# A change to a kernel

A Trainium2 kernel in raw Bass. Each change is traced through the code before it is run; then its result is given, and at the end why.

## The inputs

From the reference program:

~~~python
D_MODEL = 1024
BATCH = 1
SEQ = 1024
DEPTH = 1
N_ATT_HEADS = 8
ATT_HEAD_DIM = 128
ATT_WIDTH = N_ATT_HEADS * ATT_HEAD_DIM
KV_RANK = 256
IDX_HEADS = 8
IDX_DIM = 64
TOPK_MAX = 256
Q_BLOCK = 128
SSM_EXPAND = 2
D_INNER = SSM_EXPAND * D_MODEL
SSM_HEAD_DIM = 64
N_SSM_HEADS = D_INNER // SSM_HEAD_DIM
N_SSM_GROUPS = 4
HEADS_PER_GROUP = N_SSM_HEADS // N_SSM_GROUPS
D_STATE = 128
CONV_WIDTH = 4
CONV_DIM = D_INNER + 2 * N_SSM_GROUPS * D_STATE
CHUNK = 128
D_FF = 4 * D_MODEL
N_MOD = 6
EPS = 1e-6
IN_SPLITS = (ATT_WIDTH, KV_RANK, IDX_HEADS * IDX_DIM, IDX_DIM, IDX_HEADS,
             D_INNER, CONV_DIM, N_SSM_HEADS, D_MODEL, D_MODEL)
D_IN_PROJ = ATT_WIDTH + KV_RANK + IDX_HEADS * IDX_DIM + IDX_DIM + IDX_HEADS + D_INNER + CONV_DIM + N_SSM_HEADS + 2 * D_MODEL
kernel_name = "hybrid_dsa_ssd_adaln_block"
_drawn_inputs = setup_inputs
def setup_inputs(seed: int = 0) -> dict:
    key = jax.random.key(seed)
    ks = jax.random.split(key, 24)
    L = DEPTH
    def nrm(k, shape, scale):
        return jax.random.normal(k, shape, jnp.float32) * scale
    dt_init = jnp.exp(jax.random.uniform(ks[12], (L, N_SSM_HEADS), jnp.float32,
                                         minval=math.log(1e-3), maxval=math.log(1e-1)))
    dt_bias = dt_init + jnp.log(-jnp.expm1(-dt_init))
    a_log = jnp.log(jax.random.uniform(ks[13], (L, N_SSM_HEADS), jnp.float32, minval=1.0, maxval=16.0))
    return {
        "x": nrm(ks[0], (BATCH, SEQ, D_MODEL), 1.0),
        "c": nrm(ks[1], (BATCH, D_MODEL), 1.0),
        "ada_w": nrm(ks[2], (L, D_MODEL, N_MOD * D_MODEL), D_MODEL ** -0.5),
        "ada_b": nrm(ks[3], (L, N_MOD * D_MODEL), 0.02),
        "norm_g": 1.0 + nrm(ks[4], (L, 4, D_MODEL), 0.05),
        "w_in": nrm(ks[5], (L, D_MODEL, D_IN_PROJ), D_MODEL ** -0.5),
        "kv_norm_g": 1.0 + nrm(ks[6], (L, KV_RANK), 0.05),
        "kidx_norm_g": 1.0 + nrm(ks[7], (L, IDX_DIM), 0.05),
        "w_uk": nrm(ks[8], (L, KV_RANK, N_ATT_HEADS, ATT_HEAD_DIM), KV_RANK ** -0.5),
        "w_uv": nrm(ks[9], (L, KV_RANK, N_ATT_HEADS, ATT_HEAD_DIM), KV_RANK ** -0.5),
        "conv_w": nrm(ks[10], (L, CONV_WIDTH, CONV_DIM), CONV_WIDTH ** -0.5),
        "conv_b": nrm(ks[11], (L, CONV_DIM), 0.02),
        "dt_bias": dt_bias,
        "a_log": a_log,
        "d_skip": 1.0 + nrm(ks[14], (L, N_SSM_HEADS), 0.1),
        "ssm_norm_g": 1.0 + nrm(ks[15], (L, D_INNER), 0.05),
        "w_o_att": nrm(ks[16], (L, ATT_WIDTH, D_MODEL), ATT_WIDTH ** -0.5),
        "w_o_ssd": nrm(ks[17], (L, D_INNER, D_MODEL), D_INNER ** -0.5),
        "w_out": nrm(ks[18], (L, D_MODEL, D_MODEL), D_MODEL ** -0.5),
        "w_up": nrm(ks[19], (L, D_MODEL, D_FF), D_MODEL ** -0.5),
        "w_down": nrm(ks[20], (L, D_FF, D_MODEL), D_FF ** -0.5),
    }
def setup_inputs(seed=0):
    import zlib
    import numpy as np
    out = dict(_drawn_inputs(seed))
    spreads = {}
    factors = {'kv_norm_g': 4.764,
     'kidx_norm_g': 6.945,
     'conv_b': 23.885,
     'd_skip': 24.314,
     'ssm_norm_g': 7.73}
    for name, (base, spread) in spreads.items():
        noise = np.random.default_rng([zlib.crc32(name.encode()), seed]).standard_normal(out[name].shape)
        drawn = base * np.exp(spread * noise) if base else spread * noise
        out[name] = __import__('jax').numpy.asarray(drawn.astype(out[name].dtype))
    for name, factor in factors.items():
        out[name] = (out[name] * factor).astype(out[name].dtype)
    return out
~~~

## The kernel

This version passes the check below. Parts that the changes do not touch are left out, as marked.

~~~python
from contextlib import ExitStack
import concourse.bass as bass
from concourse import mybir
P = 128
F32 = mybir.dt.float32
F32R = mybir.dt.float32r
BF16 = mybir.dt.bfloat16
ALU = mybir.AluOpType
ACT = mybir.ActivationFunctionType
AX_X = mybir.AxisListType.X
class Count:
    def __init__(self, engine, sem):
        self.engine, self.sem, self.n, self.turn, self.per = engine, sem, 0, None, 0
    def add(self, ins):
        ins.then_inc(self.sem, 1)
        self.n += 1
        return ins
    def value(self):
        return self.n if self.turn is None else self.n + self.turn * self.per
    def wait(self):
        self.engine.wait_ge(self.sem, self.value())
    def link(self, ins):
        self.add(ins)
        self.wait()
    def step(self):
        self.engine.sem_inc(self.sem, 1)
        self.n += 1
    def enter(self, turn, per):
        self.turn, self.per, self.base = turn, per, self.n
    def leave(self, turns):
        assert self.n - self.base == self.per, (self.n - self.base, self.per)
        self.turn = None
        self.n = self.base + turns * self.per
def hybrid_block(nc, x, c, ada_w, ada_b, norm_g, w_in, kv_norm_g, kidx_norm_g, w_uk, w_uv, conv_w, conv_b,
                 dt_bias, a_log, d_skip, ssm_norm_g, w_o_att, w_o_ssd, w_out, w_up, w_down, out):
    SEQ, D = x.shape[1], x.shape[2]
    R = kv_norm_g.shape[1]
    DI = kidx_norm_g.shape[1]
    NH, HD = w_uk.shape[2], w_uk.shape[3]
# ... lines 40 to 43 left out
    HI = 8
# ... lines 45 to 52 left out
    KT = D // P
    NT = SEQ // P
    HALF = SEQ // 2
    WC = 256
# ... lines 57 to 72 left out
    N_Q, N_UK, N_GS, N_SSM = 4, 8, 10, 14
# ... lines 74 to 79 left out
    def place(name, shape, dt, offset=None):
        size = 1
        for s in shape[1:]:
            size *= s
        size = (size * (2 if dt == BF16 else 4) + 31) // 32 * 32
        if offset is None:
            offset = at[0]
            at[0] += size
        assert offset + size <= 229344, (name, offset + size)
        return nc.alloc_sbuf_tensor_at(name, shape, dt, offset=offset)
# ... lines 90 to 97 left out
    ident = place("ident", [P, P], F32)
# ... lines 99 to 111 left out
    ki_row = place("ki_row", [P, DI], F32)
# ... lines 113 to 115 left out
    w_idx = place("w_idx", [P, NT, HI], F32)
    att_stat = place("att_stat", [P, 16 * 4], F32)
    top8 = [place(f"top8_{i}", [P, 8], F32) for i in range(2)]
    R2 = at[0]
    K = 1024
    rows_a = place("rows_a", [112, P], F32, R2)
    rows_b = place("rows_b", [112, P], F32, R2 + 512)
    h_tmp = [place(f"h_tmp{i}", [P, 512], F32, R2 + (16 + 2 * i) * K) for i in range(4)]
    sq0 = place("sq0", [P, D], F32, R2 + 44 * K)
    ada0 = place("ada0", [P, KT, 2 * D], F32, ACT_AT)
    mod_row = place("mod_row", [1, 4 * D], F32, R2 + 24 * K)
    q_idx = place("q_idx", [P, 4, SEQ], F32, R2)
    ckv_hi = place("ckv_hi", [P, 2, SEQ], F32R, R2 + 16 * K)
    ckv_lo = place("ckv_lo", [P, 2, SEQ], F32R, R2 + 24 * K)
# ... lines 130 to 136 stand in the diff
    ada_raw = [place(f"ada_raw{i}", [P, KT, WC], F32, R2 + (16 + 8 * i) * K) for i in range(2)]
    DT0 = R2 + 51 * K
    dta = place("dta", [P, NT, NS], F32, DT0)
    acum = place("acum", [P, NT, NS], F32, DT0 + K)
# ... lines 141 to 145 left out
    hq = [place(f"hq{i}", [P, SEQ], F32, R2 + (16 + 12 * i) * K) for i in range(2)]
    hk = [place(f"hk{i}", [P, SEQ], F32, R2 + (20 + 12 * i) * K) for i in range(2)]
    hv = [place(f"hv{i}", [P, NT, P], F32, R2 + (24 + 12 * i) * K) for i in range(2)]
    prob = [place(f"prob{i}", [P, SEQ], F32, (R2 + 40 * K, R2 + 44 * K, R1 + 8 * K, R1 + 12 * K)[i]) for i in range(4)]
    att_o = [place(f"att_o{i}", [P, 512], F32, R2 + (48 + 2 * i) * K) for i in range(2)]
    probT = [place(f"probT{i}", [P, (NT // 2, NT)[i], 512], F32, R1 + 16 * i * K) for i in range(2)]
    xs_tm = place("xs_tm", [P, NT, DG], F32, R1)
    zy = place("zy", [P, NT, DG], F32, R1 + 16 * K)
    PADW = SEQ + 8
    c_in = [place(f"c_in{i}", [P, PADW], F32, R2 + 4128 * i) for i in range(2)]
    o = R2 + 2 * 4128
    c_out = [place(f"c_out{i}", [P, SEQ], F32, o + 4 * K * i) for i in range(2)]
# ... lines 158 to 189 left out
    with ctx:
        ps = ctx.enter_context(nc.psum_tensor("ps", [P, 8, 512], F32))
        def sem(name):
            return ctx.enter_context(nc.semaphore(name))
# ... lines 194 to 214 left out
        h_ready = sem("h_ready")
        h_split = sem("h_split")
        kv_sq, kv_var, kv_root, kv_turned, kv_out, kv_out_split = (
# ... lines 218 to 223 stand in the diff
        ada2_used, mod_ready = sem("ada2_used"), sem("mod_ready")
        topk_step = sem("topk_step")
        head_in = [sem(f"head_in{i}") for i in range(2)]
        qk_done, masked, exp_done, p_ready = (sem(n) for n in ("qk_done", "masked", "exp_done", "p_ready"))
        pt_done, pt_out, pv_done, pv_out = (sem(n) for n in ("pt_done", "pt_out", "pv_done", "pv_out"))
        att_stored = [sem(f"att_stored{i}") for i in range(2)]
# ... lines 230 to 247 left out
        up_out, u_squared, u_split, down_done, down_out = (sem(n) for n in ("up_out", "u_squared", "u_split", "down_done", "down_out"))
        block = ctx.enter_context(nc.Block())
        def key_chunks(b):
# ... lines 251 to 261 stand in the diff
            def load(n, src, dst=None, turn=None, per=0):
                s = n % 2
                if n >= 2 or turn is not None:
# ... lines 265 to 274 left out
            sp.dma_start(small_w[:, :, 0:DI + HI], cols(w, C_KI, DI + HI)).then_inc(raw_in[1], 16)
            sp.dma_start(small_w[:, :, DI + HI:NSM], cols(w, C_DT, NS)).then_inc(raw_in[1], 16)
            load(2, cols(w, C_QI))
            load(3, cols(w, C_QI + WC))
            with sp.Fori(0, 2) as i:
# ... lines 280 to 287 left out
            sp.wait_ge(unit_done, 2 * NH)
# ... lines 289 to 296 left out
            def load_head(h, p):
                def one(t):
                    return t[bass.ds(h, 1)].rearrange("a p s -> p (a s)")
                sp.dma_start(hq[p][:, :], one(q_d)).then_inc(head_in[p], 16)
                sp.dma_start(hk[p][:, :], one(k_d)).then_inc(head_in[p], 16)
                sp.dma_start(hv[p][:, :, :], v_d[:, bass.ds(h * P, P)].rearrange("(t p) d -> p t d", p=P)).then_inc(head_in[p], 16)
# ... lines 303 to 305 left out
            with sp.Fori(1, NH // 2) as i:
                for p in range(2):
                    sp.wait_ge(pv_done, 4 * i + (2 * p - 2))
                    load_head(i * 2 + p, p)
            with sp.Fori(0, NG) as g:
# ... lines 311 to 315 left out
                sp.wait_ge(w_split[0], g * 3 + N_SSM // 2)
# ... lines 317 to 371 left out
        def _(pool):
            nc.gpsimd.memset(ones[:, :], 1.0).then_inc(const_made, 1)
            nc.gpsimd.memset(ident[:, :], 0.0).then_inc(const_made, 1)
# ... lines 375 to 386 left out
            nc.gpsimd.tensor_copy(ident_bf[:, :], ident[:, :]).then_inc(const_made, 1)
            def split(n, width=KT * WC, turn=None, per=2, landed=16):
                s, v = n % 2, n // 2
                if turn is not None:
                    v = turn * (per // 2) + v
                pool.wait_ge(raw_in[s], v * 16 + (landed + (16 if n >= 2 and s == 1 else 0)))
                if n >= 2:
                    pool.wait_ge(w_used[s], v)
                pool.sem_inc(pool_own, 1)
                src, hi, lo = raw[s][:, 0:width], w_hi[s][:, 0:width], w_lo[s][:, 0:width]
                nc.gpsimd.tensor_copy(hi, src).then_inc(hi_made, 1)
                pool.wait_ge(hi_made, n + 1 if turn is None else turn * per + (n + 1))
# ... lines 399 to 405 stand in the diff
                pool.wait_ge(c_cols_in, g * 16 + 16)
                for j in range(6):
                    split(N_SSM + j, turn=g, per=6)
# ... lines 409 to 411 left out
                for k in range(NT):
                    if k >= 2:
                        pool.wait_ge(mix_done, g * NT + (k - 1))
                    pool.sem_inc(pool_own, 1)
                    xs_k = xs_tm[:, k, :].rearrange("p (h d) -> p h d", h=HG)
                    nc.gpsimd.tensor_tensor(xdt[k % 2][:, :, :], xs_k, heads(dt, k), ALU.mult).then_inc(xs_dt, 1)
                    pool.wait_ge(xs_dt, g * NT + (k + 1))
                    pool.sem_inc(pool_own, 1)
                    nc.gpsimd.tensor_tensor(xde[k % 2][:, :, :], xdt[k % 2][:, :, :], heads(dte, k), ALU.mult).then_inc(xs_dte, 1)
                    nc.gpsimd.tensor_tensor(xs_k, xs_k, spread(skip_row[:, bass.ds(g * HG, HG)], PD), ALU.mult).then_inc(xs_skip, 1)
            with pool.Fori(0, (N_ALL - N_O) // 2) as i:
                split(N_O, turn=i)
                split(N_O + 1, turn=i)
            pool.wait_ge(pool_own, N_ALL + NG * NT * 2)
        @block.tensor
        def _(pe):
# ... lines 428 to 431 left out
            def mm(o, a, b, start=False, stop=False):
                return nc.tensor.matmul(o, a, b, start=start, stop=stop)
# ... lines 434 to 477 left out
            nc.tensor.transpose(ps[:, 1, 0:112], rows_b[:, :], ident[0:112, 0:112]).then_inc(vec_turned, 1)
# ... lines 479 to 505 left out
            for g in range(2):
                for t in range(4):
                    last = nc.tensor.transpose(ps[:, g, t * P:(t + 1) * P], kidx_tm[:, 4 * g + t, :], ident[:, :])
            for r in range(2):
                for g in range(2):
                    for t in range(4):
                        last = nc.tensor.transpose(ps[:, 2 + 2 * r + g, t * P:(t + 1) * P],
                                                   ckv_tm[:, 4 * g + t, r * P:(r + 1) * P], ident[:, :])
            last.then_inc(kv_turned, 1)
            meet(pe, 3)
            i = 0
            for b in range(NT):
                for k0 in range(0, (b + 1) * P, 512):
                    n = min(512, (b + 1) * P - k0)
# ... lines 520 to 527 stand in the diff
            def fm_unit_blocks(n, u, turns):
                with pe.Fori(0, turns) as i:
                    for j in range(2):
                        first = u + 2 * j
                        pe.wait_ge(unit_out, i * 4 + (first - 2) if first >= 2 else i * 4)
                        fm_block(n + j, (first % 4) // 2, extra=i).then_inc(w_used[(n + j) % 2], 1)
# ... lines 534 to 542 left out
            for h in range(NH):
                pe.wait_ge(unit_out, u - 3)
                for q in range(2):
                    o = ps[:, 2 * (u % 4) + q, :]
                    r = slice(q * 512, q * 512 + 512)
# ... lines 548 to 555 left out
            for t in range(NT):
                pe.wait_ge(unit_out, u - 3)
                for q in range(2):
                    last = tm_token(N_UK + 1, t, ps[:, 2 * (u % 4) + q, :], 512, (ckv_hi, ckv_lo), 2, q * 512, NH * HD)
# ... lines 560 to 565 left out
            with pe.Fori(0, 8) as i:
                for s in range(2):
                    pe.wait_ge(ada2_in[s], i * 16 + 16)
                    for k in range(KT):
                        last = mm(ps[0:1, bass.ds(i, 1), s * WC:s * WC + WC], c_act[:, k:k + 1], ada_raw[s][:, k, :],
                                  start=(k == 0), stop=(k == KT - 1))
                    last.then_inc(ada2_used, 1)
            pe.wait_ge(row_out, 2)
            for m in range(4 * KT):
# ... lines 575 to 594 stand in the diff
                        pe.wait_ge(pt_out, i * 24 + 12 * p + (4, 12)[half])
                        if g >= 2:
                            pe.wait_ge(pv_out, i * 4 + (g - 1))
# ... lines 598 to 617 stand in the diff
            mm(ps[:, 0, 0:NT * NS], tri[:, :], dta[:, :, :].rearrange(flat), start=True, stop=True)
            mm(ps[:, 1, 0:NT * NS], ones[:, :], dta[:, :, :].rearrange(flat), start=True, stop=True).then_inc(acum_done, 1)
            meet(pe, 7)
            with pe.Fori(0, NG) as g:
                def turn_tile(r, src):
# ... lines 623 to 625 left out
                    for t in range(NT):
                        last = nc.tensor.transpose(ps[:, 2 * (r % 2) + t // 4, (t % 4) * P:(t % 4 + 1) * P],
                                                   src[:, t * P:(t + 1) * P], ident[:, :])
                    last.then_inc(tile_turned, 1)
                def z_block(j):
                    n = N_SSM + 3 + j
# ... lines 632 to 639 left out
                fm_block(N_SSM, 0, extra=g * 3).then_inc(w_used[0], 1)
                fm_block(N_SSM + 1, 1, extra=g * 3).then_inc(w_used[1], 1)
                pe.wait_ge(conv_in, g * 6 + 2)
                fm_block(N_SSM + 2, 0, extra=g * 3).then_inc(w_used[0], 1)
# ... lines 644 to 687 left out
                fm_block(N_SSM + 5, 0, extra=g * 3).then_inc(w_used[1], 1)
# ... lines 689 to 700 left out
            def out_block(n, j, o, turn=None):
# ... lines 702 to 707 left out
                used = (lambda k, ins: ins.then_inc(act_used, 1)) if j == 3 else None
# ... lines 709 to 766 left out
        def _(act):
            A = Count(act, act_own)
            def norm_stats(j, src, wait, sq):
                for t in range(NT):
                    wait(t)
                    ins = nc.scalar.activation(sq[:, :], src[:, t, :], ACT.Square, accum_out=stat[:, 16 * j + t:16 * j + t + 1])
                    A.link(ins)
                act.sem_inc(squares, 1)
# ... lines 775 to 800 left out
            A.link(nc.scalar.copy(vec_b[:, :], ps[:, 1, 0:112]))
# ... lines 802 to 804 left out
            nc.scalar.copy(mod_row[0:1, 0:2 * D].rearrange("p (a b) -> p a b", a=4), ps[0:1, 0:4, :]).then_inc(row_out, 1)
            act.wait_ge(mod0_done, 2)
            nc.scalar.copy(mod[:, 0:16], ps[:, 4, 0:16]).then_inc(c_ready, 1)
# ... lines 808 to 810 left out
            for t in range(NT):
                A.link(nc.scalar.activation(sq0[:, 0:R], ps[:, t, 0:R], ACT.Square, accum_out=stat[:, 64 + t:65 + t]))
                A.link(nc.scalar.activation(sq0[:, 0:DI], ps[:, t, R:R + DI], ACT.Square, accum_out=stat[:, 72 + t:73 + t]))
            act.sem_inc(kv_sq, 1)
# ... lines 815 to 817 left out
            for b in range(2):
                act.wait_ge(w_used[b], 2)
                for m in range(2):
# ... lines 821 to 827 stand in the diff
            meet(act, 3)
            i = 0
            for b in range(NT):
                for k0 in range(0, (b + 1) * P, 512):
                    n = min(512, (b + 1) * P - k0)
                    for h in range(HI):
                        act.wait_ge(logit_done, i + 1)
                        if i >= 4:
                            act.wait_ge(relu_used, i - 3)
                        nc.scalar.activation(relu_buf[:, i % 4, 0:n], ps[:, i % 4, 0:n], ACT.Relu).then_inc(relu_done, 1)
# ... lines 838 to 847 left out
            def fm_units(n, u, func, dst, turns):
                with act.Fori(0, turns) as i:
                    for j in range(4):
# ... lines 851 to 856 stand in the diff
                unit(j, ACT.Copy, q_d[j])
            for u in range(8, 24):
                act.wait_ge(unit_done, u - 7)
# ... lines 860 to 862 left out
            for b in range(4):
                act.wait_ge(spilled[b], 16 * 8)
            nc.scalar.copy(mod_row[0:1, :].rearrange("p (a b) -> p a b", a=8), ps[0:1, :, :]).then_inc(row_out, 1)
# ... lines 866 to 878 stand in the diff
                                             bias=att_stat[:, st + 1:st + 2],
                                             accum_out=att_stat[:, st + 2:st + 3]).then_inc(exp_done, 1)
# ... lines 881 to 893 stand in the diff
                        for k0 in range(0, b + 1, 4):
                            m = min(4, b + 1 - k0)
                            act.wait_ge(pt_done, i * 24 + (turns + 1))
                            if g >= 2:
                                act.wait_ge(pv_done, i * 4 + (g - 1))
# ... lines 899 to 906 stand in the diff
            nc.scalar.activation(ea[:, :, :], acum[:, :, :], ACT.Exp, scale=-1.0).then_inc(dt_exp, 1)
            nc.scalar.activation(alog_row[:, :], alog_row[:, :], ACT.Exp).then_inc(dt_exp, 1)
            act.wait_ge(dt_plus, 1)
# ... lines 910 to 917 left out
            with act.Fori(0, NG) as g:
                A.enter(g, 1)
                def evac(T):
                    if T >= 2:
                        act.wait_ge(conv_done, g * 6 + (T - 1))
                    nc.scalar.copy(c_in[T % 2][:, TAPS - 1:TAPS - 1 + SEQ].rearrange("p (a b) -> p a b", a=2),
# ... lines 924 to 935 left out
                def tile_evac(r):
                    act.wait_ge(tile_turned, g * 5 + (r + 1))
                    dst = b_tm[:, :, :] if r == 0 else xs_tm[:, :, (r - 1) * P:r * P]
                    nc.scalar.copy(dst, ps[:, 2 * (r % 2):2 * (r % 2) + 2, :].rearrange("p a (b f) -> p (a b) f", f=P)).then_inc(tile_out, 1)
                act.wait_ge(w_used[0], g * 3 + (N_SSM // 2 + 1))
# ... lines 941 to 944 left out
                act.wait_ge(w_used[1], g * 3 + (N_SSM // 2 + 1))
# ... lines 946 to 949 left out
                act.wait_ge(w_used[0], g * 3 + (N_SSM // 2 + 2))
# ... lines 951 to 966 left out
                for k in range(NT):
# ... lines 968 to 970 left out
                    nc.scalar.copy(cb_sb[:, :], ps[:, 7, 0:P]).then_inc(cb_out, 1)
                    if k >= 2:
                        act.wait_ge(mix_done, g * NT + (k - 1))
                    for h in range(HG):
                        ins = nc.scalar.activation(decay[k % 2][:, h, :], ps[:, h // 4, (h % 4) * P:(h % 4 + 1) * P], ACT.Exp,
                                                   bias=acum[:, k, bass.ds(g * HG + h, 1)])
                    ins.then_inc(decay_done, 1)
# ... lines 978 to 983 left out
                act.wait_ge(w_used[1], g * 3 + (N_SSM // 2 + 3))
# ... lines 985 to 987 left out
                for m in range(2):
                    act.wait_ge(ga_out, g * 2 + (m + 1))
                    act.dma_start(gate_d[bass.ds(g * 2 + m, 1)].rearrange("a p s -> p (a s)"),
                                  c_in[m][:, TAPS - 1:TAPS - 1 + SEQ]).then_inc(ga_stored[m], 16)
# ... lines 992 to 1012 left out
            for k in range(KT):
                act.wait_ge(act_in[k % 2], 16 * (k // 2 + 1))
                nc.scalar.copy(a_hi[:, k, :], act_raw[k % 2][:, :]).then_inc(hi_copied, 1)
# ... lines 1016 to 1018 left out
            with act.Fori(0, 2) as i:
# ... lines 1020 to 1022 left out
                for k in range(KT):
                    act.wait_ge(act_used, i * 8 + (k + 1))
                    act.wait_ge(act_in[k % 2], i * 64 + (64 + 16 * (k // 2 + 1)))
                    nc.scalar.copy(a_hi[:, k, :], act_raw[k % 2][:, :]).then_inc(hi_copied, 1)
# ... lines 1027 to 1030 left out
            for k in range(KT):
                nc.scalar.copy(a_hi[:, k, :], acc[:, k, :]).then_inc(hi_copied, 1)
# ... lines 1033 to 1037 left out
            for j in range(4):
                for t in range(NT):
                    act.wait_ge(merge_done, 8 * j + t + 1)
                    nc.scalar.copy(x_tm[:, t, j * WC:(j + 1) * WC], ps[:, t, 0:WC]).then_inc(merge_out, 1)
# ... lines 1042 to 1065 left out
        def _(dve):
            V = Count(dve, dve_own)
            ve = nc.vector
            def norm_roots(j):
# ... lines 1070 to 1072 left out
                ve.tensor_scalar(st, st, 1.0 / D, EPS, ALU.mult, ALU.add).then_inc(vars_ready, 1)
# ... lines 1074 to 1076 left out
            def norm_scale(j):
                rs = norm_roots(j)
                for t in range(NT):
                    ve.tensor_scalar(x_tm[:, t, :], x_tm[:, t, :], rs[:, t:t + 1], None, ALU.mult).then_inc(normed, 1)
# ... lines 1081 to 1090 left out
            V.link(ve.tensor_tensor(mod[:, 0:16], mod[:, 0:16], vec_a[:, 0:16], ALU.add))
            V.link(ve.tensor_scalar(gain[:, 0:KT], mod[:, 8:16], 1.0, None, ALU.add))
            ve.tensor_tensor(gain[:, 0:KT], gain[:, 0:KT], vec_a[:, 56:64], ALU.mult).then_inc(gain_ready, 1)
# ... lines 1094 to 1097 left out
            V.link(ve.tensor_scalar(stat[:, 64:72], stat[:, 64:72], 1.0 / R, EPS, ALU.mult, ALU.add))
            ve.tensor_scalar(stat[:, 72:80], stat[:, 72:80], 1.0 / DI, EPS, ALU.mult, ALU.add).then_inc(kv_var, 1)
            dve.wait_ge(kv_root, 1)
            V.link(ve.reciprocal(stat[:, 80:96], stat[:, 64:80]))
            for t in range(NT):
                ve.scalar_tensor_tensor(ckv_tm[:, t, :], ps[:, t, 0:R], stat[:, 80 + t:81 + t], kv_row[:, :],
                                        ALU.mult, ALU.mult)
                for half in range(2):
                    ve.scalar_tensor_tensor(kidx_tm[:, t, half * DI:half * DI + DI], ps[:, t, R:R + DI],
                                            stat[:, 88 + t:89 + t], ki_row[:, :], ALU.mult, ALU.mult)
# ... lines 1108 to 1135 stand in the diff
                if b:
                    V.link(ve.memset(bias_bf[:, b, 0:b * P], 0.0))
# ... lines 1138 to 1143 stand in the diff
                    ve.tensor_tensor(d, d, future[:, :], ALU.add).then_inc(topk_step, 1)
                done += 2
                with dve.Fori(0, ROUNDS) as i:
                    V.enter(i, 4)
# ... lines 1148 to 1155 left out
                    V.leave(ROUNDS)
                done += 4 * ROUNDS
                dve.wait_ge(topk_step, done)
                for j, b in enumerate((b0, b0 + 1)):
                    V.link(ve.tensor_scalar(bias_bf[:, b, 0:(b + 1) * P], pair[j], TAKEN, NEG, ALU.not_equal, ALU.mult))
            dve.wait_ge(mod_ready, 1)
            V.link(ve.tensor_tensor(mod[:, 16:48], mod[:, 16:48], vec_a[:, 16:48], ALU.add))
            V.link(ve.tensor_scalar(gain[:, KT:2 * KT], mod[:, 32:40], 1.0, None, ALU.add))
            V.link(ve.tensor_tensor(gain[:, KT:2 * KT], gain[:, KT:2 * KT], vec_a[:, 72:80], ALU.mult))
# ... lines 1165 to 1175 stand in the diff
                        dve.wait_ge(qk_done, i * STEPS + (t + 1))
                        s = ps[:, 2 * (t % 2):2 * (t % 2) + 2, :].rearrange("p a b -> p (a b)")[:, 0:n]
                        V.step()
                        V.link(ve.tensor_tensor_reduce(out=prob[t % 4][:, 0:n], in0=s, in1=bias_bf[:, b, 0:n], scale=1.0,
                                                       scalar=TAKEN, op0=ALU.add, op1=ALU.max,
# ... lines 1181 to 1194 stand in the diff
                return row[:, :].rearrange("p (o h) -> p o h", o=1).broadcast_to(rows8)
            V.link(ve.tensor_tensor(dt[:, :, :], dt[:, :, :], every_chunk(dtb_row), ALU.add))
            ve.scalar_tensor_tensor(acum[:, :, :], dt[:, :, :], -1.0, dt[:, :, :], ALU.mult, ALU.max).then_inc(dt_abs, 1)
            dve.wait_ge(dt_exp, 2)
            ve.tensor_scalar(dte[:, :, :], ea[:, :, :], 1.0, None, ALU.add).then_inc(dt_plus, 1)
# ... lines 1200 to 1202 left out
            V.link(ve.tensor_tensor(dec[:, :, :], dec[:, :, :], dta[:, :, :], ALU.add))
            V.link(ve.scalar_tensor_tensor(dte[:, :, :], dte[:, :, :], -1.0, dta[:, :, :], ALU.add, ALU.add))
            V.link(ve.reciprocal(dte[:, :, :], dte[:, :, :]))
            V.link(ve.tensor_tensor(dec[:, :, :], dec[:, :, :], dte[:, :, :], ALU.mult))
            V.link(ve.tensor_tensor(dec[:, :, :], dec[:, :, :], ea[:, :, :], ALU.mult))
            V.link(ve.scalar_tensor_tensor(dt[:, :, :], dt[:, :, :], 0.0, dec[:, :, :], ALU.max, ALU.add))
            V.link(ve.tensor_scalar(alog_row[:, :], alog_row[:, :], -1.0, None, ALU.mult))
            ve.tensor_tensor(dta[:, :, :], dt[:, :, :], every_chunk(alog_row), ALU.mult).then_inc(dta_ready, 1)
            dve.wait_ge(aend_out, 3)
            V.link(ve.tensor_tensor(dte[:, :, :].rearrange("p c h -> p (c h)"), ps[:, 1, 0:NT * NS],
                                    acum[:, :, :].rearrange("p c h -> p (c h)"), ALU.add))
            dve.sem_inc(dte_ready, 1)
# ... lines 1215 to 1217 left out
            with dve.Fori(0, NG) as g:
                V.enter(g, 6 * (TAPS - 1) + 4 * NT - 2)
                ve.tensor_copy(dta_g[:, :, :], dta[:, :, bass.ds(g * HG, HG)]).then_inc(dtag_ready, 1)
                for T in range(6):
# ... lines 1222 to 1225 left out
                    for j in range(TAPS):
# ... lines 1227 to 1233 left out
                        else:
                            ve.scalar_tensor_tensor(o, src, wj, o, ALU.mult, ALU.add).then_inc(conv_done, 1)
# ... lines 1236 to 1240 left out
                def mix_in(k):
                    dve.wait_ge(decay_done, g * NT + (k + 1))
                    ve.tensor_tensor(decay[k % 2][:, :, :], decay[k % 2][:, :, :],
                                     cb_sb[:, :].rearrange("p (o l) -> p o l", o=1).broadcast_to([P, HG, P]), ALU.mult).then_inc(mix_ready, 1)
# ... lines 1245 to 1247 left out
                for k in range(NT):
# ... lines 1249 to 1253 left out
                    elif k < NT - 1:
                        V.link(ve.tensor_tensor(state[:, :, :], state[:, :, :], spread(heads(dec, k), PD), ALU.mult))
                        ve.tensor_tensor(state[:, :, :], state[:, :, :], bank(6), ALU.add).then_inc(state_ready, 1)
# ... lines 1257 to 1265 left out
                    ve.tensor_tensor(z, z, y, ALU.mult).then_inc(y_ready, 1)
                dve.wait_ge(gn_squares, g * NT + NT)
                ve.tensor_scalar(stat[:, 96:104], stat[:, 96:104], 1.0 / DG, EPS, ALU.mult, ALU.add).then_inc(gn_var, 1)
                dve.wait_ge(gn_root, g + 1)
                V.link(ve.reciprocal(stat[:, 104:112], stat[:, 96:104]))
                for k in range(NT):
                    ve.tensor_scalar(zy[:, k, :], zy[:, k, :], stat[:, 104 + k:105 + k], None, ALU.mult).then_inc(gn_ready, 1)
# ... lines 1273 to 1276 left out
            def act_lo(first, src=None):
                for k in range(KT):
                    dve.wait_ge(hi_copied, first + (k + 1))
                    raw_k = act_raw[k % 2][:, :] if src is None else src[:, k, :]
                    ve.tensor_tensor(a_lo[:, k, :], raw_k, a_hi[:, k, :].bitcast(F32), ALU.subtract).then_inc(act_split, 1)
            def gate_block(n, j, turn):
                dve.wait_ge(w_used[n % 2], turn * 2 + (n // 2 + 1))
                dve.wait_ge(gates_in[j % 2], turn * 32 + 16 * (j // 2 + 1))
                for b in range(4):
                    m, q = divmod(b, 2)
                    r = slice(q * 512, q * 512 + 512)
                    ve.tensor_tensor(gated[b % 2][:, :], ps[:, 4 * (j % 2) + b, :], gates[j % 2][:, m, r], ALU.mult).then_inc(gate_used, 1)
# ... lines 1289 to 1301 left out
            for i in range(2 * KT):
                if i >= 2:
                    dve.wait_ge(diag_used, i - 1)
                ve.tensor_scalar(diag[i % 2][:, :], ident[:, :], gate_cols[:, i:i + 1], None, ALU.mult).then_inc(diag_made, 1)
# ... lines 1306 to 1308 left out
            for t in range(NT):
                V.link(ve.scalar_tensor_tensor(x_tm[:, t, :], x_tm[:, t, :], rs[:, t:t + 1], row[0][:, :], ALU.mult, ALU.mult))
                dve.wait_ge(res_in[t % 4], 16 * (t // 4 + 1))
                ve.tensor_tensor(x_tm[:, t, :], x_tm[:, t, :], x_in[t % 4][:, :], ALU.add).then_inc(x1_made, 1)
# ... lines 1313 to 1324 left out
            def add_down(c, t, first=False):
# ... lines 1326 to 1328 left out
                ve.tensor_tensor(x_tm[:, t, :].rearrange("p (a b) -> p a b", a=2), x_tm[:, t, :].rearrange("p (a b) -> p a b", a=2),
                                 ps[:, 4 + 2 * (t % 2):6 + 2 * (t % 2), :], ALU.add).then_inc(down_out, 1)
# ... lines 1331 to 1350 left out
            for t in range(NT):
                V.link(ve.scalar_tensor_tensor(x_tm[:, t, :], x_tm[:, t, :], rs[:, t:t + 1], row[1][:, :], ALU.mult, ALU.mult))
                dve.wait_ge(res_in[t % 4], 16 * (t // 4 + 3))
                ve.tensor_tensor(x_tm[:, t, :], x_tm[:, t, :], x_in[t % 4][:, :], ALU.add).then_inc(out_made, 1)
# ... lines 1355 to 1374 left out
~~~

## The check

Each version is built for the chip and then run in the instruction-level simulator with its race detector on. The run must end, and the outputs must be finite and agree with the reference within bounds. A version can fail by a data race, a semaphore race, a deadlock, NaN or inf, wrong values, a read of memory that it has not written, or a refusal by the build. The simulator fills memory that was never written with NaN and refuses most reads of bytes that still belong to an earlier tile.

## Change 1, to the kernel above

~~~diff
--- before.py
+++ after.py
@@ -130,7 +130,7 @@
     ckv_tm = place("ckv_tm", [P, NT, R], F32, R2 + 32 * K)
     kidx_tm = place("kidx_tm", [P, NT, P], F32, R2 + 40 * K)
     relu_buf = place("relu_buf", [P, 4, 512], F32, R2 + 40 * K)
-    k_idx = place("k_idx", [P, SEQ], F32, R2 + 48 * K)
+    k_idx_half = [place(f"k_idx_half{i}", [P, SEQ], F32, R2 + (48 + 4 * i) * K) for i in range(2)]
     score = place("score", [P, NT, SEQ], F32, R1)
     bias_bf = place("bias_bf", [P, NT, SEQ], BF16, R2)
     spill = [place(f"spill{i}", [P, SEQ], F32, R2 + (32 + 4 * i) * K) for i in range(4)]
@@ -218,6 +218,7 @@
             sem(n) for n in ("kv_sq", "kv_var", "kv_root", "kv_turned", "kv_out", "kv_out_split"))
         qi_out = sem("qi_out")
         logit_done, relu_done, relu_used = sem("logit_done"), sem("relu_done"), sem("relu_used")
+        weighted = sem("weighted")
         unit_done, unit_out = sem("unit_done"), sem("unit_out")
         spilled = [sem(f"spilled{i}") for i in range(4)]
         ada2_in = [sem(f"ada2_in{i}") for i in range(2)]
@@ -251,11 +252,25 @@
             return [(k0, min(512, (b + 1) * P - k0)) for k0 in range(0, (b + 1) * P, 512)]
         def spread(ap, n):
             return ap.rearrange("p (h o) -> p h o", o=1).broadcast_to([P, HG, n])
+        SCORED = NT - 1
+        def scores(e, b0, b1, first, add):
+            i = HI * sum(len(key_chunks(b)) for b in range(b0))
+            for b in range(b0, b1):
+                for k0, n in key_chunks(b):
+                    s = score[:, b, k0:k0 + n]
+                    for h in range(HI):
+                        e.wait_ge(relu_done, i + 1)
+                        if i:
+                            e.wait_ge(relu_used, i)
+                        weigh = add if h else first
+                        weigh(s, relu_buf[:, i % 4, 0:n], w_idx[:, b, h:h + 1]).then_inc(relu_used, 1)
+                        i += 1
         def meet(e, i):
             e.drain().then_inc(met, 1)
             e.wait_ge(met, 3 * (i + 1))
         def cols(w, c0, n=WC):
             return w[:, bass.ds(c0, n)].rearrange("(k p) c -> p k c", p=P)
+        STEPS = 2 * NT
         W3 = "p (k c) -> p k c"
         @block.sync
         def _(sp):
@@ -399,7 +414,15 @@
                 nc.gpsimd.tensor_tensor(lo, src, hi.bitcast(F32), ALU.subtract).then_inc(w_split[s], 1)
             split(0)
             split(1, width=KT * NSM, landed=32)
-            with pool.Fori(0, (N_SSM - 2) // 2) as i:
+            with pool.Fori(0, 2) as i:
+                split(2, turn=i)
+                split(3, turn=i)
+            weights = Count(pool, weighted)
+            def weigh_add(s, r, w):
+                weights.link(nc.gpsimd.tensor_scalar(r, r, w, None, ALU.mult))
+                return nc.gpsimd.tensor_tensor(s, s, r, ALU.add)
+            scores(pool, SCORED, NT, lambda s, r, w: nc.gpsimd.tensor_scalar(s, r, w, None, ALU.mult), weigh_add)
+            with pool.Fori(2, (N_SSM - 2) // 2) as i:
                 split(2, turn=i)
                 split(3, turn=i)
             with pool.Fori(0, NG) as g:
@@ -520,8 +543,7 @@
                     for h in range(HI):
                         if i >= 4:
                             pe.wait_ge(relu_done, i - 3)
-                        o = DI * (h % 2)
-                        mm(ps[:, i % 4, 0:n], q_idx[o:o + DI, h // 2, b * P:(b + 1) * P], k_idx[o:o + DI, k0:k0 + n],
+                        mm(ps[:, i % 4, 0:n], q_idx[:, h // 2, b * P:(b + 1) * P], k_idx_half[h % 2][:, k0:k0 + n],
                            start=True, stop=True).then_inc(logit_done, 1)
                         i += 1
             meet(pe, 4)
@@ -575,20 +597,18 @@
                 last = mm(ps[:, 0, m:m + 1], mod_row[0:1, m * P:(m + 1) * P], ones[0:1, 0:1], start=True, stop=True)
             last.then_inc(mod0_done, 1)
             meet(pe, 5)
-            STEPS = 2 * NT
-            with pe.Fori(0, NH // 2) as i:
-                turns = 0
-                for t in range(STEPS + 3):
-                    if t < STEPS:
-                        p, b = divmod(t, NT)
+            def attend(i, positions, turns, last=False):
+                for t in positions:
+                    if t < STEPS or not last:
+                        p, b = t // NT % 2, t % NT
                         if b == 0:
-                            pe.wait_ge(head_in[p], i * 48 + 48)
+                            pe.wait_ge(head_in[p], i * 48 + 48 * (1 + t // STEPS))
                         if t >= 2:
                             pe.wait_ge(masked, i * STEPS + (t - 1))
                         for j, (k0, n) in enumerate(key_chunks(b)):
-                            last = mm(ps[:, 2 * (t % 2) + j, 0:n], hq[p][:, b * P:(b + 1) * P], hk[p][:, k0:k0 + n],
-                                      start=True, stop=True)
-                        last.then_inc(qk_done, 1)
+                            ins = mm(ps[:, 2 * (t % 2) + j, 0:n], hq[p][:, b * P:(b + 1) * P], hk[p][:, k0:k0 + n],
+                                     start=True, stop=True)
+                        ins.then_inc(qk_done, 1)
                     if t >= 6 and (t - 3) % 4 == 3:
                         g = (t - 3) // 4
                         p, half = divmod(g, 2)
@@ -598,20 +618,24 @@
                         nk = 4 * half + 4
                         for k in range(nk):
                             q0 = max(0, k - 4 * half) * P
-                            last = mm(ps[:, 6 + g % 2, q0:512], hv[p][:, k, :], probT[g % 2][:, k, q0:512],
-                                      start=(k == 0), stop=(k == nk - 1))
-                        last.then_inc(pv_done, 1)
-                    if 2 <= t <= STEPS + 1:
+                            ins = mm(ps[:, 6 + g % 2, q0:512], hv[p][:, k, :], probT[g % 2][:, k, q0:512],
+                                     start=(k == 0), stop=(k == nk - 1))
+                        ins.then_inc(pv_done, 1)
+                    if t >= 2 and (t < STEPS + 2 or not last):
                         b = (t - 2) % NT
                         pe.wait_ge(p_ready, i * STEPS + (t - 1))
                         for k in range(b + 1):
                             if k % 4 == 0 and turns >= 2:
                                 pe.wait_ge(pt_out, i * 24 + (turns - 1))
-                            last = nc.tensor.transpose(ps[:, 4 + turns % 2, (k % 4) * P:(k % 4 + 1) * P],
-                                                       prob[(t - 2) % 4][:, k * P:(k + 1) * P], ident[:, :])
+                            ins = nc.tensor.transpose(ps[:, 4 + turns % 2, (k % 4) * P:(k % 4 + 1) * P],
+                                                      prob[(t - 2) % 4][:, k * P:(k + 1) * P], ident[:, :])
                             if k % 4 == 3 or k == b:
-                                last.then_inc(pt_done, 1)
+                                ins.then_inc(pt_done, 1)
                                 turns += 1
+            attend(0, range(3), 0)
+            with pe.Fori(0, NH // 2 - 1) as i:
+                attend(i, range(3, STEPS + 3), 1)
+            attend(NH // 2 - 1, range(3, STEPS + 3), 1, last=True)
             meet(pe, 6)
             pe.wait_ge(dta_ready, 1)
             flat = "p c h -> p (c h)"
@@ -821,7 +845,9 @@
                     nc.scalar.copy(q_idx[:, 2 * b + m, :].rearrange("p (a b) -> p a b", a=2),
                                    ps[:, 4 * b + 2 * m:4 * b + 2 * m + 2, :]).then_inc(qi_out, 1)
             act.wait_ge(kv_turned, 1)
-            nc.scalar.copy(k_idx[:, :].rearrange("p (a b) -> p a b", a=2), ps[:, 0:2, :])
+            for i in range(2):
+                half = slice(DI * i, DI * i + DI)
+                nc.scalar.copy(k_idx_half[i][half, :].rearrange("p (a b) -> p a b", a=2), ps[half, 0:2, :])
             for r in range(2):
                 nc.scalar.copy(sq0[:, :].rearrange("p (a b) -> p a b", a=2), ps[:, 2 + 2 * r:4 + 2 * r, :]).then_inc(kv_out, 1)
                 act.wait_ge(kv_out_split, r + 1)
@@ -851,6 +877,7 @@
                         if j % 2 == 0:
                             act.wait_ge(w_used[(n + j // 2) % 2], (n + j // 2) // 2 + 1 + i)
                         unit(u + j, func, dst(i, j), turn=i, per=4)
+            act.wait_ge(relu_used, HI * sum(len(key_chunks(b)) for b in range(NT)))
             for j in range(8):
                 if j % 2 == 0:
                     act.wait_ge(w_used[(j // 2) % 2], 3 + j // 4)
@@ -866,13 +893,10 @@
             act.wait_ge(mod0_done, 3)
             nc.scalar.copy(mod[:, 16:48], ps[:, 0, 0:32]).then_inc(mod_ready, 1)
             meet(act, 5)
-            STEPS = 2 * NT
-            with act.Fori(0, NH // 2) as i:
-                turns = 0
-                for t in range(STEPS + 3):
-                    if t < STEPS:
-                        b = t % NT
-                        n = (b + 1) * P
+            def attend(i, positions, turns, last=False):
+                for t in positions:
+                    if t < STEPS or not last:
+                        n = (t % NT + 1) * P
                         act.wait_ge(masked, i * STEPS + (t + 1))
                         st = 4 * (t % 4)
                         nc.scalar.activation(prob[t % 4][:, 0:n], prob[t % 4][:, 0:n], ACT.Exp, scale=SCALE,
@@ -881,13 +905,12 @@
                     if t >= 6 and (t - 3) % 4 == 3:
                         g = (t - 3) // 4
                         act.wait_ge(pv_done, i * 4 + (g + 1))
-                        if g >= 2:
-                            act.wait_ge(att_stored[g % 2], i * 32 + 16)
+                        act.wait_ge(att_stored[g % 2], i * 32 + 16 * (g // 2 + 1))
                         nc.scalar.copy(att_o[g % 2][:, :], ps[:, 6 + g % 2, :]).then_inc(pv_out, 1)
                         act.wait_ge(pv_out, i * 4 + (g + 1))
                         dst = acts_d[bass.ds(i * 2 + g // 2, 1)].rearrange("a p s -> p (a s)")
                         act.dma_start(dst[:, (g % 2) * 512:(g % 2) * 512 + 512], att_o[g % 2][:, :]).then_inc(att_stored[g % 2], 16)
-                    if 2 <= t <= STEPS + 1:
+                    if t >= 2 and (t < STEPS + 2 or not last):
                         b = (t - 2) % NT
                         g = (t - 2) // 4
                         q0 = (b % 4) * P
@@ -899,8 +922,14 @@
                             nc.scalar.copy(probT[g % 2][:, k0:k0 + m, q0:q0 + P],
                                            ps[:, 4 + turns % 2, 0:m * P].rearrange("p (k q) -> p k q", k=m)).then_inc(pt_out, 1)
                             turns += 1
-                for p in range(2):
-                    act.wait_ge(att_stored[p], i * 32 + 32)
+            for p in range(2):
+                act.sem_inc(att_stored[p], 16)
+            attend(0, range(3), 0)
+            with act.Fori(0, NH // 2 - 1) as i:
+                attend(i, range(3, STEPS + 3), 1)
+            attend(NH // 2 - 1, range(3, STEPS + 3), 1, last=True)
+            for p in range(2):
+                act.wait_ge(att_stored[p], 16 * (NH + 1))
             meet(act, 6)
             flat = "p c h -> p (c h)"
             act.wait_ge(dt_abs, 1)
@@ -1108,28 +1137,16 @@
                 ve.tensor_scalar(w_idx[:, t, :], ps[:, t, R + DI:R + DI + HI], HI ** -0.5, None, ALU.mult)
                 ve.tensor_copy(dt[:, t, :], ps[:, t, R + DI + HI:R + NSM])
             meet(dve, 2)
+            for i in range(2):
+                V.link(ve.memset(k_idx_half[1 - i][DI * i:DI * i + DI, :], 0.0))
             for r in range(2):
                 dve.wait_ge(kv_out, r + 1)
                 V.link(ve.tensor_copy(ckv_hi[:, r, :], sq0[:, :]))
                 V.link(ve.tensor_tensor(ckv_lo[:, r, :], sq0[:, :], ckv_hi[:, r, :].bitcast(F32), ALU.subtract))
                 dve.sem_inc(kv_out_split, 1)
             meet(dve, 3)
-            i = 0
-            for b in range(NT):
-                for k0 in range(0, (b + 1) * P, 512):
-                    n = min(512, (b + 1) * P - k0)
-                    s = score[:, b, k0:k0 + n]
-                    for h in range(HI):
-                        dve.wait_ge(relu_done, i + 1)
-                        r = relu_buf[:, i % 4, 0:n]
-                        w = w_idx[:, b, h:h + 1]
-                        if h:
-                            dve.wait_ge(relu_used, i)
-                            ins = ve.scalar_tensor_tensor(s, r, w, s, ALU.mult, ALU.add)
-                        else:
-                            ins = ve.tensor_scalar(s, r, w, None, ALU.mult)
-                        ins.then_inc(relu_used, 1)
-                        i += 1
+            scores(dve, 0, SCORED, lambda s, r, w: ve.tensor_scalar(s, r, w, None, ALU.mult),
+                   lambda s, r, w: ve.scalar_tensor_tensor(s, r, w, s, ALU.mult, ALU.add))
             meet(dve, 4)
             ROUNDS = TOPK // 8
             for b in range(2):
@@ -1138,6 +1155,8 @@
                 V.link(ve.tensor_copy(bias_bf[:, b, b * P:(b + 1) * P], future[:, :]))
             done = 0
             for b0 in range(2, NT, 2):
+                if b0 == SCORED:
+                    dve.wait_ge(relu_used, HI * sum(len(key_chunks(b)) for b in range(NT)))
                 pair = [score[:, b, 0:(b + 1) * P] for b in (b0, b0 + 1)]
                 for j, b in enumerate((b0, b0 + 1)):
                     d = score[:, b, b * P:(b + 1) * P]
@@ -1165,11 +1184,9 @@
             V.link(ve.tensor_tensor(gate_cols[:, 0:KT], mod[:, 16:24], vec_a[:, 64:72], ALU.mult))
             V.link(ve.tensor_tensor(gate_cols[:, KT:2 * KT], mod[:, 40:48], vec_a[:, 80:88], ALU.mult))
             meet(dve, 5)
-            STEPS = 2 * NT
-            with dve.Fori(0, NH // 2) as i:
-                V.enter(i, 3 * STEPS)
-                for t in range(STEPS + 1):
-                    if t < STEPS:
+            def attend(i, positions, last=False):
+                for t in positions:
+                    if t < STEPS or not last:
                         b = t % NT
                         n = (b + 1) * P
                         st = 4 * (t % 4)
@@ -1181,14 +1198,18 @@
                                                        accum_out=att_stat[:, st:st + 1]))
                         ve.tensor_scalar(att_stat[:, st + 1:st + 2], att_stat[:, st:st + 1], -SCALE, None, ALU.mult).then_inc(masked, 1)
                     if t >= 1:
-                        b = (t - 1) % NT
-                        n = (b + 1) * P
+                        n = ((t - 1) % NT + 1) * P
                         st = 4 * ((t - 1) % 4)
                         dve.wait_ge(exp_done, i * STEPS + t)
                         V.link(ve.reciprocal(att_stat[:, st + 3:st + 4], att_stat[:, st + 2:st + 3]))
                         ve.tensor_scalar(prob[(t - 1) % 4][:, 0:n], prob[(t - 1) % 4][:, 0:n], att_stat[:, st + 3:st + 4],
                                          None, ALU.mult).then_inc(p_ready, 1)
-                V.leave(NH // 2)
+            attend(0, range(1))
+            with dve.Fori(0, NH // 2 - 1) as i:
+                V.enter(i, 3 * STEPS)
+                attend(i, range(1, STEPS + 1))
+                V.leave(NH // 2 - 1)
+            attend(NH // 2 - 1, range(1, STEPS + 1), last=True)
             meet(dve, 6)
             rows8 = [P, NT, NS]
             def every_chunk(row):
~~~

### Trace

1. Hunks in order.
- 130: `k_idx` (R2+48K, 4 KiB) becomes `k_idx_half[0..1]` at R2+48K and R2+52K.
- 218: adds semaphore `weighted`.
- 251: adds `SCORED = NT - 1`, `scores(...)` over `score`, `relu_buf`, `w_idx`, with `relu_done` and `relu_used`; moves `STEPS`.
- 399: the Pool runs two split turns, then scores block SCORED, then splits from turn 2.
- 520: logit matmuls contract 128 rows against `k_idx_half[h % 2]`.
- 575, 598: PE attention becomes `attend`, with a prologue, 3 loop turns and a tail.
- 821: ScalarE fills two half-partition key copies.
- 851: ScalarE waits `relu_used` for the total.
- 866, 881, 899: ScalarE attention becomes `attend`; `att_stored` is pre-incremented by 16.
- 1108: DVE memsets the zero halves; its scoring covers blocks 0 to SCORED-1.
- 1138: DVE waits on `relu_used` if `b0 == SCORED`.
- 1165, 1181: DVE attention becomes `attend`.

2. Key halves. ScalarE writes rows 0-63 of half 0 and rows 64-127 of half 1. The memset `k_idx_half[1 - i][DI * i:DI * i + DI, :]` zeroes half 1 rows 0-63 (i=0) and half 0 rows 64-127 (i=1). All 256 partition rows are covered before `meet(..., 3)`, where each engine drains. `kidx_tm` holds the key twice, so the transposed banks 0-1 have it on both partition halves. Head h at rows `64*(h%2)` of `q_idx` therefore meets its key, and the other head meets zeros. Values agree with the old 64-row product.

3. Does R2+52K..56K hold something live? `acum` is at DT0+K = R2+52K, but it is first written after attention. `dt` is written before `meet(dve, 2)`, and its placement is left out (lines 99 to 115 or 141 to 145). This cannot be settled from the printed lines.

4. Pool scoring, counts. `key_chunks` gives 1 chunk for b=0..3 and 2 for b=4..7. SCORED is 7, so DVE takes (4+6)*8 = 80 heads, i = 0..79, and the Pool takes i = 80..95. The first Pool trip waits `relu_done >= 81` and `relu_used >= 80`, so every DVE increment is in before the Pool's first. `relu_used` thus has one ordered chain, and ScalarE's `i - 3` waits remain unambiguous. For h>0 the Pool multiplies `r` in place, waits through `weights.link`, then adds into `s`; the next trip waits `relu_used >= i`. The operands are SBUF only, which the Trainium skill's PSUM page requires of GpSimd. `w_idx` was written before `meet(dve, 2)`, and `relu_done` follows `meet(act, 3)`.

5. Could the Pool's stop deadlock? It has split 0, 1, then turns 0 and 1 (blocks 2 to 5). Turn 1 needs `w_used >= 2`, met by the q-index blocks, which precede the logits. Logits need no block past 3. ScalarE needs `relu_used` up to 92 from the Pool, which needs only `relu_done`. No cycle shows. Split's formulas take `turn=2..5` unchanged, and `weighted` keeps `pool_own` at its old total.

6. `relu_buf` at R2+40K..48K shares bytes with `spill[2]` and `spill[3]`. The Pool may still read it after `meet(act, 4)`, but the new `act.wait_ge(relu_used, 96)` stands before the first `unit`. That closes this reuse.

7. Top-k's read of `score[:, 7, :]`. The Pool now writes it, and the Pool is not in `meet`: the target is `3 * (i + 1)`, for PE, ScalarE and DVE. What orders DVE after the Pool? The intended line is
`if b0 == SCORED: dve.wait_ge(relu_used, ...)`
inside `for b0 in range(2, NT, 2)`. NT is 8, so b0 is 2, 4, 6, and SCORED is 7. The condition is false on every trip, so no such wait is emitted. At b0 = 6, `pair` includes b = 7, and
`ve.tensor_tensor(d, d, future[:, :], ALU.add)`
reads and writes `score[:, 7, 896:1024]`.

8. Does something else order it? ScalarE's last relu trip, i=95, waits `relu_used >= 92`. Through `meet` 4 DVE therefore inherits Pool trips 80..91. Trips 92..95 are heads 4..7 of chunk 512..1023 of block 7, each doing `tensor_tensor(s, s, r, ALU.add)` on columns 512..1023. ScalarE's wait for 96 comes after its meet 4: PE passes meet 4 before the unit blocks which ScalarE's units follow, so that meet cannot sit later. DVE's own last scoring wait is below 80. Between meet 4 and b0=6 the printed DVE waits are on `topk_step`, incremented by DVE in the printed lines, and on V. Rounds lines 1148 to 1155 are left out, though they belong to DVE's own round count of four. Nothing printed orders trips 92..95 before DVE's accesses.

9. The remaining places: attention boundary. PE turn i at t=3 has `turns = 1`, so it skips the `pt_out` wait on bank 5, whose last reader was the ScalarE copy of transpose 24i-1. At t=18 of the previous turn, the PV step g=3 waits `pt_out >= (i-1)*24 + 12 + 12 = 24i`, so that read is done. Bank 6 at g=0 waits `pt_out >= 24i+4`, from ScalarE copies issued after its `pv_out` wait. `probT[1]` at g=1 follows ScalarE's t=18 wait `pv_done >= 4i`. These close.

10. Heads: at t=16 PE waits `head_in[0] >= 48*(i+2)`; SP loads that head after `pv_done >= 4i+2`, reached at t=10, so there is no cycle. DVE counts per loop turn, t=1..16: 2 score counts and 1 reciprocal link each, 48 = `3 * STEPS`. `att_stored` starts at 16; each parity stores 8 times, giving 144 = `16 * (NH + 1)`. A left-out reader of `att_stored` cannot be judged.

11. Weighing. The missing wait in step 7 is certain, because its condition is a Python constant that is never true. On most schedules the Pool may finish before pair 6, with blocks 2 to 5 taking many rounds first, so values could come out right. The order is nevertheless absent, and a race detector that follows semaphore order meets it at the first DVE access to block 7. The unseen place of `dt` is only a possible fault. The forecast is a data race between the Pool's last adds to `score[:, 7]` and the DVE's top-k.

Verdict before the run: it fails with a data race (chance of passing: 5 in 100).

### Result

The version failed with a data race.

~~~text
RaceCondition: Single-core race (core 0)
READ(score_97) without proper synchronization with prior op WRITE(score_97) which is Pool instruction #56, but this READ is only synchronized with Pool instructions through #48.
Prior Instruction I-706 :  PL TensorTensor wait:S[weighted]>=14 out=[dt.float32@score_97_set+7680:[[8192, 128], [1, 512]]] in=[dt.float32@score_97_set+7680:[[8192, 128], [1, 512]], dt.float32@relu_buf_94_set+1536:[[2048, 128], [1, 512]]] op=AluOpType.add  update:S[relu_used]++1
Current Instruction I-10341 : DVE TensorTensor out=[dt.float32@score_97_set+8064:[[8192, 128], [1, 128]]] in=[dt.float32@score_97_set+8064:[[8192, 128], [1, 128]], dt.float32@future_62_set:[[128, 128], [1, 128]]] op=AluOpType.add  update:S[topk_step]++1
~~~

## Trying a fix

Step 7 found it: `b0 == SCORED` is never true. Columns 7680 and 8064 lie in block 7. Step 8's unordered trips 92 to 95 are Pool instructions #49 to #56, past #48, and `weighted>=14` marks the last. The wait must stand at the pair that contains `SCORED`.

~~~diff
--- before.py
+++ after.py
@@ -1156,5 +1156,5 @@
             done = 0
             for b0 in range(2, NT, 2):
-                if b0 == SCORED:
+                if SCORED in (b0, b0 + 1):
                     dve.wait_ge(relu_used, HI * sum(len(key_chunks(b)) for b in range(NT)))
                 pair = [score[:, b, 0:(b + 1) * P] for b in (b0, b0 + 1)]
~~~

At `b0` = 6 the DVE now waits for `relu_used` 80 + 16 = 96, which covers every Pool add to block 7 before the first top-k access. The Pool's last trips need only `relu_done`, already complete, so no cycle arises. No space or count changes. The rebuilt attention loops, their `att_stored` offset against left-out waits, and unseen placements were beyond the stopping point; their printed counts agree, so a pass is likely. Chance of passing: 85 in 100.

The patched version passed the check.

The run confirms that a wait for all 96 `relu_used` increments at `b0` = 6 removes the race in the check; the patched version was not run on a chip. It cures the fault. It holds block 6's first add as well, though the Pool writes only block 7, and gives up that small overlap. The forecast's "need only `relu_done`" is false: those trips also wait on `relu_used` and `weighted`, both already counted or raised by the Pool itself.

## Why change 1 failed

The rule that decides the case comes from the code and the message: no semaphore orders DVE's access to block 7 after the Pool's last four trips. The Trainium skill, on its page "Trainium Architecture — The Big Picture", calls unsynchronised concurrent access to the same memory a real hazard. Before the change DVE wrote every score itself and drained in `meet(dve, 4)`. DVE runs the rounds of blocks 2 to 5 first, but those rounds wait on nothing that the Pool's last four trips raise.

The trace in hindsight. Steps 7 and 8 decided it and hold; step 8 even gave the inherited order exactly. Step 5's "which needs only `relu_done`" is false, and step 4 had it right: the Pool's trips also wait on `relu_used`, of which DVE raises the first 80, and on `weighted`. DVE's trips need only `relu_done` and their own earlier counts, so there is still no cycle. The pass of the patched version settles, for the check, the left-out placement of `dt` in step 3 and the doubt about a left-out reader of `att_stored` in step 10. Step 8 rested on lines 1148 to 1155 and on the unseen position of ScalarE's `meet` 4; the message bears both out. Step 11's remark that the Pool may finish first on most schedules is a guess, not run.

To carry over. When part of a loop's work moves to another engine and the consumer's wait stands behind a build-time condition, run that condition over every value of the consumer's loop, here 2, 4, 6 against 7. Check too whether the new producer takes part in the barrier that used to order the data.
